# A change to a kernel

A Trainium2 kernel in Tile. Each change is traced through the code before it is run; then its result is given, and at the end why.

## The inputs

From the reference program:

~~~python
D_MODEL = 1024
BATCH = 1
SEQ = 512
DEPTH = 2
HEAD_DIM = 64
ROPE_THETA = 10000.0
EPS = 1e-6
NEG = -1e30
D_FF = 4 * D_MODEL
N_MEM = 256
MEM_HEADS = 4
NSA_HEADS = 12
NSA_KV_HEADS = 3
NSA_GQA = NSA_HEADS // NSA_KV_HEADS
CMP_BLOCK = 32
CMP_STRIDE = 16
CMP_HIDDEN = 256
SEL_BLOCK = 64
SEL_TOPK = 16
WINDOW = 512
NSA_Q_BLOCK = 32
SEL_FORCE = 1e9
DIL_PATTERNS = ((128, 1), (512, 4), (2048, 16))
N_DIL_GROUPS = 3
DIL_SLOTS = 8
DIL_Q_BLOCK = 64
N_A_LAYERS = DEPTH // 2
N_B_LAYERS = DEPTH - N_A_LAYERS
MEM_W = MEM_HEADS * HEAD_DIM
A_Q = NSA_HEADS * HEAD_DIM
A_KV = NSA_KV_HEADS * HEAD_DIM
A_GATES = 3 * NSA_HEADS
A_IN = A_Q + 6 * A_KV + MEM_W + A_GATES
A_OUT = A_Q + MEM_W
A_SPLITS = (A_Q, A_Q + A_KV, A_Q + 2 * A_KV, A_Q + 3 * A_KV, A_Q + 4 * A_KV, A_Q + 5 * A_KV, A_Q + 6 * A_KV, A_Q + 6 * A_KV + MEM_W)
B_Q = N_DIL_GROUPS * DIL_SLOTS * HEAD_DIM
B_IN = B_Q + MEM_W
B_OUT = DIL_SLOTS * HEAD_DIM + MEM_W
SHARED_KV = 2 * DIL_SLOTS * HEAD_DIM
~~~

The reference program's inputs, by name, type and shape:

~~~text
x: float32 [1, 512, 1024]
mem: float32 [1, 256, 1024]
attn_norm: float32 [2, 1024]
mlp_norm: float32 [2, 1024]
w_up: float32 [2, 1024, 4096]
w_down: float32 [2, 4096, 1024]
mem_norm: float32 [2, 1024]
w_mem_kv: float32 [2, 1024, 512]
mem_q_norm: float32 [2, 64]
mem_k_norm: float32 [2, 64]
a_w_in: float32 [1, 1024, 2212]
a_w_out: float32 [1, 1024, 1024]
a_q_norm: float32 [1, 64]
a_k_norm: float32 [1, 3, 64]
a_cmp_pos: float32 [1, 2, 32, 64]
a_cmp_w1: float32 [1, 2, 2048, 256]
a_cmp_b1: float32 [1, 2, 256]
a_cmp_w2: float32 [1, 2, 256, 64]
a_cmp_b2: float32 [1, 2, 64]
kv_norm: float32 [1024]
w_kv_shared: float32 [1024, 1024]
kv_k_norm: float32 [64]
b_w_in: float32 [1, 1024, 1792]
b_w_out: float32 [1, 768, 1024]
b_q_norm: float32 [1, 3, 64]
~~~

## The kernel

This version passes the check below. Parts that the changes do not touch are left out, as marked.

~~~python
from contextlib import ExitStack
import numpy as np
import concourse.bass as bass
import concourse.tile as tile
from concourse import mybir
F32 = mybir.dt.float32
F32R = mybir.dt.float32r
AF = mybir.ActivationFunctionType
ALU = mybir.AluOpType
AX = mybir.AxisListType
P = 128
D = 1024
S = 512
NB = 4
KT = 8
HD = 64
EPS = 1e-6
NMEM = 256
NEGM = -1e30
GV = ["attn0", "mlp0", "kv", "attn1", "mlp1", "mem0", "mem1"]
GR = ["aq", "ak1", "ak2", "ak0", "mq0", "mk0", "mq1", "mk1", "kk", "bq0", "bq1", "bq2", "b2k", "b2v"]
def bcast(ap, dim, n):
    a = [list(x) for x in ap.ap]
    a.insert(dim, [0, n])
    return bass.AP(tensor=ap.tensor, offset=ap.offset, ap=a)
def kpair(ki, hl):
    return ki[:, hl : hl + 2, :].rearrange("p t d -> p (t d)")
class K:
    def __init__(self, ctx, tc, ins, out):
# ... lines 30 to 50 stand in the diff
        nc = self.nc
        p = t.shape[0]
        shp = list(t.shape)
        ln = self.t("sm", shp)
        y0 = self.t("sm", shp)
        a = self.t("sm", shp)
        nc.scalar.activation(ln, t, AF.Ln)
        nc.scalar.activation(y0, ln, AF.Exp, scale=-0.5)
        nc.vector.tensor_tensor(out=a, in0=y0, in1=y0, op=ALU.mult)
        nc.vector.scalar_tensor_tensor(out=a, in0=a, scalar=-0.5, in1=t, op0=ALU.mult, op1=ALU.mult)
        nc.vector.scalar_tensor_tensor(out=out, in0=a, scalar=1.5, in1=y0, op0=ALU.add, op1=ALU.mult)
    def wload(self, src, lo="v"):
        nc = self.nc
        n = src.shape[-1]
        st = self.t("st", [P, n])
        nc.sync.dma_start(st, src)
        w = self.t("w", [P, 2, n], F32R)
        nc.scalar.activation(w[:, 0, :], st, AF.Copy)
        e = nc.vector if lo == "v" else nc.gpsimd
        e.tensor_tensor(out=w[:, 1, :], in0=st, in1=w[:, 0, :], op=ALU.subtract)
        return w
    def mm3(self, ps, lh, rh, start, stop):
        mm = self.nc.tensor.matmul
        mm(ps, lh[0], rh[0], start=start, stop=False)
        mm(ps, lh[0], rh[1], start=False, stop=False)
        mm(ps, lh[1], rh[0], start=False, stop=stop)
    def gcol(self, gname):
        g = self.t("gcur", [P, HD])
        self.nc.gpsimd.dma_start(g[:, 0:KT], self.ins["gv"][GV.index(gname)])
        return g
# ... lines 81 to 83 left out
        self.nc.gpsimd.dma_start(g, bass.AP(tensor=src.tensor, offset=src.offset, ap=[[0, P], [1, n * HD]]))
        return g
    def part(self, dst, src, g):
        nc = self.nc
        nc.scalar.activation(dst[:, 0], src, AF.Copy, scale=g)
        nc.vector.scalar_tensor_tensor(
            out=dst[:, 1], in0=src, scalar=g, in1=dst[:, 0], op0=ALU.mult, op1=ALU.subtract
        )
    def xg(self, x, gname):
        g = self.gcol(gname)
        out = []
        for k in range(KT):
            a = self.t("act", [P, 2, S], F32R)
            self.part(a, x[k], g[:, k : k + 1])
            out.append(a)
        return out
    def split(self, dst, src, hi="a"):
        nc = self.nc
        if hi == "a":
            nc.scalar.activation(dst[:, 0], src, AF.Copy)
# ... lines 104 to 129 stand in the diff
        nc.gpsimd.dma_start(self.cs, ins["cs"])
        self.ccm = self.c("ccm", [P, NB, 32])
        nc.gpsimd.dma_start(self.ccm, ins["ccm"])
        self.zc = self.c("zc", [P, 1])
        nc.gpsimd.dma_start(self.zc, ins["zc"])
        self.idr = self.c("idr", [P, P], F32R)
        nc.vector.tensor_copy(self.idr, self.idf)
        self.onr = self.c("onr", [P, P], F32R)
        o = self.t("tmp", [P, P])
        nc.vector.memset(o, 1.0)
        nc.vector.tensor_copy(self.onr, o)
        self.bm0 = self.c("bm0", [P, 256], F32R)
        self.bm12 = self.c("bm12", [P, 2, P], F32R)
# ... lines 143 to 148 left out
    def stats_bcast(self, want):
        nc = self.nc
        ps = self.ps(self.pO, [P, S])
        for k in range(KT):
            q = self.t("raw", [P, S])
            nc.scalar.activation(q, self.x[k], AF.Square)
            s = self.t("act", [P, 2, S], F32R)
            nc.vector.tensor_copy(s[:, 0, :], q)
            nc.gpsimd.tensor_tensor(out=s[:, 1, :], in0=q, in1=s[:, 0, :], op=ALU.subtract)
            nc.tensor.matmul(ps, self.onr, s[:, 0, :], start=k == 0, stop=False)
            nc.tensor.matmul(ps, self.onr, s[:, 1, :], start=False, stop=k == KT - 1)
        t = self.t("raw", [P, S])
        nc.vector.tensor_scalar(out=t, in0=ps, scalar1=1.0 / D, scalar2=EPS, op0=ALU.mult, op1=ALU.add)
        if want == "R2":
            r2 = self.t("raw", [P, S])
            nc.vector.reciprocal(out=r2, in_=t)
            return r2
        pt = self.ps(self.pT, [P, NB, 32])
        for b in range(NB):
            nc.tensor.transpose(pt[:, b, :], t[0:32, b * P : (b + 1) * P], self.idf[0:32, 0:32])
        return self.rcols(pt[:, :, 0])
# ... lines 170 to 179 left out
    def stats_rows(self, src, n):
# ... lines 181 to 183 left out
        for b in range(n):
            st = self.t("st", [P, D])
# ... lines 186 to 189 left out
    def normf(self, raw, nh, e, post=None):
# ... lines 191 to 201 left out
    def rope(self, G, cs):
        e = self.nc.gpsimd
        p, nh, _ = G.shape
        B = self.t("tmp", [p, nh, HD])
        h4 = lambda a: a.rearrange("p h (t d) -> p h t d", t=2)
        cb = lambda j: bcast(bcast(cs[:, j, :], 1, 2), 1, nh)
# ... lines 208 to 211 left out
    def mem_kv(self, l):
        nc, ins = self.nc, self.ins
        r, e = self.stats_rows(ins["mem"], 2)
        g = self.gcol(f"mem{l}")
        tiles = []
        for j in range(2):
            st = self.t("st", [P, 4, NMEM])
            nc.sync.dma_start(st, ins["memT"][j])
            for jj in range(2):
                a = self.t("act", [P, 2, 2, NMEM], F32R)
                for q in range(2):
                    k = j * 4 + jj * 2 + q
                    self.part(a[:, :, q, :], st[:, jj * 2 + q, :], g[:, k : k + 1])
                tiles.append(a)
        kf = self.t("memf", [P, 2, 2, 256])
        def evac(b, ps):
            nc.scalar.activation(kf[:, b, 1, :], ps[:, 256:512], AF.Copy, scale=r[:, b : b + 1])
            f = self.normf(ps[:, 0:256], 4, e[:, b : b + 1])
            nc.vector.tensor_tensor(
                out=kf[:, b, 0, :].rearrange("p (h d) -> p h d", d=HD),
                in0=ps[:, 0:256].rearrange("p (h d) -> p h d", d=HD), in1=bcast(f, 2, HD), op=ALU.mult,
            )
        stat = lambda k, b: [tiles[k // 2][:, h, k % 2, b * P : (b + 1) * P] for h in (0, 1)]
        self.proj(None, ins["w_mem"][l], 512, evac, blocks=2, stat=stat)
        return kf
    def mem_attn(self, l, kf, xg, wsrc, e):
        nc = self.nc
        q4 = [self.t("q4", [P, 2, S], F32R) for _ in range(2)]
        gq = self.grow(f"mq{l}")
        nc.vector.tensor_scalar(out=gq, in0=gq, scalar1=HD**-0.5, scalar2=None, op0=ALU.mult)
        def evac(b, ps):
            f = self.normf(ps, 4, e[:, b : b + 1])
            G = self.t("tmp", [P, 4, HD])
            nc.vector.tensor_tensor(
                out=G, in0=ps.rearrange("p (h d) -> p h d", d=HD), in1=bcast(gq[:, 0], 1, 4), op=ALU.mult
            )
            blk = slice(b * P, (b + 1) * P)
            self.q_out(G, f, [q4[0][:, :, blk], q4[1][:, :, blk]])
        self.proj(xg, wsrc, 256, evac, per=4)
        gk = self.grow(f"mk{l}", tag="gcur")
        kk = [self.t("k4", [P, 4, NMEM], F32R) for _ in range(2)]
        for b in range(2):
# ... lines 254 to 257 left out
            ki = self.t("qki", [P, 4, 3, HD], F32R)
# ... lines 259 to 265 left out
        for pr in range(2):
            O = self.ps(self.pO, [P, S])
            pTs = []
            for hp in range(2):
                h = pr * 2 + hp
                pT = self.t("pt4", [P, 2, S])
                for ih in range(2):
                    Sp = self.ps(self.pS, [P, 2, NMEM])
# ... lines 274 to 280 left out
                    p, sm = self.soft(Sp, 2, NMEM)
# ... lines 282 to 298 left out
            oT = self.t("act", [P, 2, S], F32R)
            self.split(oT, O)
            outs.append(oT)
        return outs
    def ksplit(self, ki, src):
        nc = self.nc
        nc.vector.tensor_copy(ki[:, :, 0, :], src)
        nc.vector.tensor_copy(ki[:, :, 2, :], src)
        nc.vector.tensor_tensor(out=ki[:, :, 1, :], in0=src, in1=ki[:, :, 0, :], op=ALU.subtract)
    def soft(self, Sp, nb, n):
        nc = self.nc
# ... lines 310 to 316 stand in the diff
    def pscale(self, p, c):
        self.nc.gpsimd.tensor_scalar(out=p, in0=p, scalar1=c, scalar2=1.0, op0=ALU.mult, op1=ALU.mult)
    def evT(self, dst, src):
        self.n += 1
        if self.n % 2:
            self.nc.vector.tensor_copy(dst, src)
        else:
            self.nc.scalar.activation(dst, src, AF.Copy)
    def q_out(self, t, f, dsts):
# ... lines 326 to 332 left out
        for j in range(0, nq, 4):
            n = min(4, nq - j)
            pt = self.ps(self.pT, [P, n, P])
            for h in range(n):
                nc.tensor.transpose(pt[:, h, :].bitcast(F32R), qi[:, j + h].rearrange("p t d -> p (t d)"), self.idr)
            for h in range(0, n, 2):
                d = dsts[(j + h) // 2]
                if callable(d):
                    d(pt[:, h : h + 2, :])
                else:
# ... lines 343 to 356 stand in the diff
        for b in range(NB):
            t = raw0[b]
            nc.vector.tensor_scalar(
                out=gt[:, b, :], in0=t[:, 384:420], scalar1=nr[:, b : b + 1], scalar2=80.0, op0=ALU.mult, op1=ALU.min
            )
            nc.scalar.activation(gt[:, b, :], gt[:, b, :], AF.Exp)
# ... lines 363 to 381 stand in the diff
        nc.gpsimd.dma_start(csc, ins["csc"])
        kc2s = [self.t("w", [P, 3 * S + 16]) for _ in range(2)]
        for kc2 in kc2s:
            nc.vector.memset(kc2[:, 3 * S - 1 :], 0.0)
        for j in range(3):
            pt = self.ps(self.pT, [P, S])
            for b in range(NB):
                nc.tensor.transpose(pt[:, b * P : (b + 1) * P], raw0[b][:, j * P : (j + 1) * P], self.idf)
# ... lines 390 to 395 left out
        for which in range(2):
            kc2 = kc2s[which]
            ps = self.ps(self.pacc, [96, 256])
            ws = [self.wload(ins["w_c1"][which, j]) for j in range(4)]
            for j in range(4):
                tbf = self.t("tmp", [P, 4, 96])
                src = bass.AP(
                    tensor=kc2.tensor, offset=kc2[:, 8 * j :].offset,
                    ap=[list(kc2.ap[0]), [2, 4], [S, 3], [16, 32]],
                )
                pj = pos[:, which, 4 * j : 4 * j + 4]
                nc.vector.tensor_tensor(
# ... lines 408 to 414 stand in the diff
                        ps, [tb[:, h, i, :] for h in (0, 1)],
                        [ws[j][:, h, i * 256 : (i + 1) * 256] for h in (0, 1)],
                        j == 0 and i == 0, j == 3 and i == 3,
                    )
            b1 = self.t("tmp", [96, 256])
            src = ins["b_c1"]
            nc.gpsimd.dma_start(b1, bass.AP(tensor=src.tensor, offset=src.offset + 256 * which, ap=[[0, 96], [1, 256]]))
            u = self.t("raw", [96, 256])
            nc.vector.tensor_tensor(out=u, in0=ps, in1=b1, op=ALU.add)
# ... lines 424 to 442 left out
            if which == 0:
# ... lines 444 to 449 left out
                G = self.t("tmp", [96, 1, HD])
# ... lines 451 to 454 left out
                ki = self.t("ki", [96, 1, 3, HD], F32R)
                self.ksplit(ki, G)
                pt = self.ps(self.pT, [P, 2, 96])
                for hl in (0, 1):
                    nc.tensor.transpose(pt[:, hl, :].bitcast(F32R), kpair(ki[:, 0], hl), self.idr[0:96, 0:96])
                nc.vector.tensor_copy(KC, pt)
            else:
# ... lines 462 to 477 stand in the diff
        v = self.t("x", [P, NB, 2, HD])
        gn = self.grow("aq", 3)
        nc.vector.tensor_scalar(out=gn[:, 0], in0=gn[:, 0], scalar1=HD**-0.5, scalar2=None, op0=ALU.mult)
        def evac(b, ps):
            nc.scalar.activation(v[:, b].rearrange("p a d -> p (a d)"), ps[:, 384:512], AF.Copy, scale=r[:, b : b + 1])
            f = self.normf(ps[:, 0:384], 6, e[:, b : b + 1])
            h6 = ps[:, 0:384].rearrange("p (h d) -> p h d", d=HD)
            t = self.t("tmp", [P, 6, HD])
            nc.vector.tensor_tensor(out=t[:, 0:4], in0=h6[:, 0:4], in1=bcast(gn[:, 0], 1, 4), op=ALU.mult)
            nc.vector.tensor_tensor(out=t[:, 4:6], in0=h6[:, 4:6], in1=gn[:, 1:3], op=ALU.mult)
            self.rope(t, self.cs[:, b])
            blk = slice(b * P, (b + 1) * P)
            self.q_out(t, f, [q4[0][:, :, blk], q4[1][:, :, blk]])
            ki = self.t("ki", [P, 2, 3, HD], F32R)
            self.ksplit(ki, t[:, 4:6])
            pt = self.ps(self.pT, [P, 2, 2, P])
            for hl in (0, 1):
                for br in (0, 1):
# ... lines 496 to 503 stand in the diff
            for h in range(4):
                for hl in (0, 1):
                    nc.tensor.matmul(
                        Sc[:, h, :], q4[h // 2][:, h % 2, i * P : (i + 1) * P], KC[:, hl, g * 32 : (g + 1) * 32],
                        start=hl == 0, stop=hl == 1,
                    )
            s = self.t("tmp", [P, 4, 32])
            nc.vector.tensor_tensor(out=s, in0=Sc, in1=bcast(self.ccm[:, i, :], 1, 4), op=ALU.add)
# ... lines 512 to 518 left out
            gc = gt[:, i, :].rearrange("p (h b) -> p h b", b=3)[:, 4 * g : 4 * g + 4, 0]
            if i == 0:
                nc.vector.scalar_tensor_tensor(out=z, in0=z, scalar=self.zc, in1=gc, op0=ALU.mult, op1=ALU.mult)
            else:
                nc.vector.tensor_tensor(out=z, in0=z, in1=gc, op=ALU.mult)
            nc.gpsimd.tensor_tensor(out=s, in0=s, in1=bcast(z, 2, 32), op=ALU.mult)
            nc.tensor.transpose(pc[:, i * P : (i + 1) * P], s.rearrange("p h c -> p (h c)"), self.idf)
        nc.vector.tensor_copy(pcT, pc)
# ... lines 527 to 533 stand in the diff
                nj = 2 * half + 2
                for br in range(2):
                    for j in range(nj):
                        o = P if j == nj - 1 else 0
# ... lines 538 to 546 stand in the diff
        return outs
    def half_a(self, g, h, q, kk, half, gt):
        nc = self.nc
        if half == 0:
            t = self.t("pt4", [P, 2, 2, 256])
            out = [t[:, 0], t[:, 1]]
        else:
            out = [self.t("pt4", [P, 4, 256]) for _ in range(2)]
        for ii in range(2):
            i = half * 2 + ii
            n = (i + 1) * P
            blk = slice(i * P, (i + 1) * P)
            sm = self.t("sm2", [P, 2])
            if i <= 1:
                Sp = self.ps(self.pS, [P, 2, n])
# ... lines 562 to 564 left out
                Sb = [Sp[:, 0, :], Sp[:, 1, :]]
                nm = self.t("sm", [P, 2])
                nc.vector.tensor_reduce(out=nm, in_=Sp, axis=AX.X, op=ALU.max, negate=True)
                nms = [nm[:, 0:1], nm[:, 1:2]]
            else:
                Sb, nms = [], []
                for br in range(2):
                    Sp = self.ps(self.pS, [P, n])
                    for hl in (0, 1):
                        nc.tensor.matmul(Sp, q[:, blk], kk[hl][:, br, 0:n], start=hl == 0, stop=False)
                    nc.tensor.matmul(Sp[:, blk], self.idr, self.cm, start=False, stop=True)
                    nm = self.t("sm", [P, 1])
# ... lines 577 to 667 stand in the diff
                rw = ps[:, hf * 256 : (hf + 1) * 256]
                f = self.normf(rw, 4, e[:, b : b + 1])
                kh = kt[:, hf * 4 : hf * 4 + 4]
                nc.vector.tensor_tensor(
                    out=kh, in0=rw.rearrange("p (h d) -> p h d", d=HD), in1=bcast(gk[:, 0], 1, 4), op=ALU.mult
# ... lines 673 to 687 stand in the diff
        nc.vector.tensor_scalar(out=gq, in0=gq, scalar1=HD**-0.5, scalar2=None, op0=ALU.mult)
        def evac(b, ps):
            f = self.normf(ps, 6, e[:, b : b + 1])
            t = self.t("tmp", [P, 6, HD])
            nc.vector.tensor_tensor(
                out=t.rearrange("p (g s) d -> p g s d", s=2), in0=ps.rearrange("p (g s d) -> p g s d", s=2, d=HD),
                in1=bcast(gq, 2, 2), op=ALU.mult,
# ... lines 695 to 707 stand in the diff
            ki = self.t("ki", [P, 2, 3, HD], F32R)
            self.ksplit(ki, kn[b][:, 2 * sp : 2 * sp + 2, :])
            pt = self.ps(self.pT, [P, 2, 2, P])
            for s in range(2):
                for hl in (0, 1):
# ... lines 713 to 728 stand in the diff
        O1 = self.ps(self.pO, [P, S])
# ... lines 730 to 787 stand in the diff
            for s in range(2):
                nc.tensor.matmul(
                    O0[s * 64 : s * 64 + 64, j * P : j * P + n], vn[:, j, s * HD : (s + 1) * HD], pT0[s][:, j, 0:n],
                    start=j == 0, stop=j == NB - 1,
                )
        for r in range(4):
            for s in range(2):
                nc.tensor.matmul(
                    O1[s * 64 : s * 64 + 64, r * P : (r + 1) * P], vp[:, r, s * HD : (s + 1) * HD], pT1[s][:, r, :],
                    start=True, stop=True,
                )
        pt = self.ps(self.pT, [4, S])
# ... lines 800 to 806 stand in the diff
        s0 = self.t("stt", [P, NB, 4])
        nc.vector.tensor_copy(s0, pt)
        m = self.t("sm", [P, NB, 2])
        nc.vector.tensor_tensor(out=m, in0=s0[:, :, 0:2], in1=st1[:, :, 0:2], op=ALU.min)
        ee = self.t("sm", [P, 2, NB, 2])
        nc.vector.tensor_tensor(out=ee[:, 0], in0=m, in1=s0[:, :, 0:2], op=ALU.subtract)
        nc.vector.tensor_tensor(out=ee[:, 1], in0=m, in1=st1[:, :, 0:2], op=ALU.subtract)
        nc.scalar.activation(ee, ee, AF.Exp)
# ... lines 815 to 824 left out
        pt = self.ps(self.pT, [8, S])
# ... lines 826 to 829 left out
        rows = self.t("raw", [8, S], F32R)
        nc.vector.tensor_copy(rows, pt)
        acc = self.t("raw", [P, S])
        for w_, O in enumerate((O0, O1)):
            pc = self.ps(self.pT, [P, S])
            nc.tensor.matmul(pc, self.sel[:, w_, :], rows, start=True, stop=True)
            cb = self.t("raw", [P, S])
# ... lines 837 to 855 stand in the diff
        k = K(ctx, tc, ins, out)
        nc = tc.nc
        xd = k.dram.tile([KT, P, S], F32, name="xd")
        k.setup()
        k.layer_a()
        if stop != "a":
            k.mlp(0, xd)
# ... lines 863 to 869 left out
def constants():
    c = {}
    c["ident"] = np.eye(P, dtype=np.float32)
    q, kk = np.arange(P)[:, None], np.arange(P)[None, :]
    neg = lambda ok: np.where(ok, 0.0, NEGM).astype(np.float32)
    caus = neg(kk <= q)
    t = np.arange(S).reshape(NB, P).T[:, :, None]
    blk = np.arange(32)[None, None, :]
# ... lines 878 to 888 stand in the diff
            for s in range(2):
                sel[part * 4 + w * 2 + s, w, s * 64 : s * 64 + 64] = 1.0
    c["sel"] = sel
    inv = (10000.0 ** (-np.arange(32) / 32.0)).astype(np.float32)
    def cs(pos):
        ang = (pos.astype(np.float32)[:, None] * inv[None, :]).astype(np.float32).astype(np.float64)
        return np.stack([np.cos(ang), np.sin(ang)], axis=1).astype(np.float32)
    c["cs"] = np.ascontiguousarray(cs(np.arange(S)).reshape(NB, P, 2, 32).transpose(1, 0, 2, 3))
    c["csc"] = np.tile(cs(np.arange(32) * 16 + 31), (3, 1, 1))
    return c
def layout(inp):
# ... lines 900 to 908 left out
    gv = [a["attn_norm"][0], a["mlp_norm"][0], a["kv_norm"], a["attn_norm"][1], a["mlp_norm"][1],
# ... lines 910 to 922 left out
    q, kc, vc, ks, vs, kw, vw, qm, gl = np.split(wa, np.cumsum([768, 192, 192, 192, 192, 192, 192, 256])[:], axis=1)
    o["w_a0"] = ktiles(np.concatenate([kc, vc, gl], axis=1), 2)
# ... lines 925 to 929 left out
    o["w_am"] = ktiles(qm, 4)
    o["w_ao"] = mtiles(a["a_w_out"][0])
# ... lines 932 to 937 left out
    o["w_kv"] = np.stack([ktiles(wk[:, :512], 2), ktiles(wk[:, 512:], 2)])
    wb = a["b_w_in"][0]
    wq = wb[:, :1536].reshape(D, 3, 4, 2, HD)
    o["w_bq"] = np.stack([ktiles(ca(wq[:, :, s]).reshape(D, 384), 2) for s in range(4)])
    o["w_bm"] = ktiles(ca(wb[:, 1536:]), 4)
    o["w_bo"] = mtiles(a["b_w_out"][0])
# ... lines 944 to 953 left out
    ins = {
        k: nc.dram_tensor(f"in_{k}_dram", v.shape, mybir.dt.from_np(v.dtype), kind="ExternalInput").ap()
        for k, v in arrays.items()
    }
# ... lines 958 to 963 left out
~~~

## The check

Each version is built for the chip and then run in the instruction-level simulator with its race detector on. The run must end, and the outputs must be finite and agree with the reference within bounds. A version can fail by a data race, a semaphore race, a deadlock, NaN or inf, wrong values, a read of memory that it has not written, or a refusal by the build. The simulator fills memory that was never written with NaN and refuses most reads of bytes that still belong to an earlier tile. Tile gives a tile its slot at its first write; tiles of one tag take their slots in the order in which the code first writes them, while other ready work may be reordered; a deadlock over slots is found when the kernel is built.

## Change 1, to the kernel above

~~~diff
--- before.py
+++ after.py
@@ -30,21 +30,22 @@
         self.tc, self.nc, self.ins, self.out = tc, tc.nc, ins, out
         ps = lambda n, b: ctx.enter_context(tc.tile_pool(name=n, bufs=b, space=bass.MemoryType.PSUM))
         sb = lambda n, b: ctx.enter_context(tc.tile_pool(name=n, bufs=b))
-        self.pacc, self.pS, self.pT, self.pO = ps("acc", 2), ps("ps", 2), ps("pt", 2), ps("po", 2)
+        self.pacc, self.pS, self.pT, self.pO = ps("acc", 1), ps("ps", 3), ps("pt", 2), ps("po", 2)
         self.one = sb("one", 1)
         self.sb = sb("sb", 1)
         self.dram = ctx.enter_context(tc.tile_pool(name="dram", bufs=1, space=bass.MemoryType.DRAM))
         self.n = 0
+        self.lab = "s"
     BUFS = dict(
-        act=12, st=2, w=5, k4=4, q4=3, pt4=3, p4=2, raw=3, tmp=4, qki=2, ki=2, x=8, sm=10, sm2=6, memf=1,
-        gcur=1, gain=2, stt=4,
+        act=12, st=3, w=5, k4=4, q4=3, pt4=3, p2=6, raw=3, tmp=4, qki=2, ki=2, x=8, sm=10, sm2=6, memf=1,
+        gcur=1, gain=2, stt=4, vcb=1,
     )
     def t(self, tag, shape, dt=F32):
         self.n += 1
-        return self.sb.tile(shape, dt, name=f"{tag}_{self.n}", tag=tag, bufs=self.BUFS[tag])
+        return self.sb.tile(shape, dt, name=f"{self.lab}_{tag}_{self.n}", tag=tag, bufs=self.BUFS[tag])
     def ps(self, pool, shape, dt=F32):
         self.n += 1
-        return pool.tile(shape, dt, name=f"ps{self.n}", tag=pool.name)
+        return pool.tile(shape, dt, name=f"{self.lab}_{pool.name}_{self.n}", tag=pool.name)
     def c(self, name, shape, dt=F32):
         return self.one.tile(shape, dt, name=name)
     def rsqrt(self, t, out, n):
@@ -104,26 +105,44 @@
         else:
             nc.vector.tensor_copy(dst[:, 0], src)
         nc.vector.tensor_tensor(out=dst[:, 1], in0=src, in1=dst[:, 0], op=ALU.subtract)
-    def proj(self, xg, wsrc, n, evac, blocks=NB, per=2, stat=None):
-        ws = [self.wload(wsrc[j]) for j in range(KT // per)]
+    def proj(self, xg, wsrc, n, evac, blocks=NB, per=2, stat=None, wide=False, pool=None, lo="v"):
+        ws = []
+        if not stat:
+            stat = lambda k, b: [xg[k][:, h, b * P : (b + 1) * P] for h in (0, 1)]
+        def step(ps, k, b):
+            w = ws[k // per]
+            o = (k % per) * n
+            self.mm3(ps, stat(k, b), [w[:, h, o : o + n] for h in (0, 1)], k == 0, k == KT - 1)
+        if wide:
+            banks = [self.ps(self.pacc if b == 0 else self.pS, [P, n]) for b in range(blocks)]
+            for k in range(KT):
+                if k % per == 0:
+                    ws.append(self.wload(wsrc[k // per]))
+                for b in range(blocks):
+                    step(banks[b], k, b)
+            for b in range(blocks):
+                evac(b, banks[b])
+            return
+        for j in range(KT // per):
+            ws.append(self.wload(wsrc[j], lo[j % len(lo)]))
         for b in range(blocks):
-            ps = self.ps(self.pacc, [P, n])
+            ps = self.ps(pool or self.pacc, [P, n])
             for k in range(KT):
-                w = ws[k // per]
-                o = (k % per) * n
-                if stat:
-                    lh = stat(k, b)
-                else:
-                    lh = [xg[k][:, h, b * P : (b + 1) * P] for h in (0, 1)]
-                self.mm3(ps, lh, [w[:, h, o : o + n] for h in (0, 1)], k == 0, k == KT - 1)
+                step(ps, k, b)
             evac(b, ps)
     def setup(self):
         nc, ins = self.nc, self.ins
+        nc.scalar.preload_act_table_set("natural_log_exp_and_others")
         self.x = []
+        g = self.gcol("attn0")
+        self.xg0 = []
         for k in range(KT):
             x = self.t("x", [P, S])
-            nc.sync.dma_start(x, ins["xT"][k])
-            self.x.append(x)
+            nc.scalar.dma_start(x, ins["xT"][k])
+            a = self.t("act", [P, 2, S], F32R)
+            self.part(a, x, g[:, k : k + 1])
+            self.xg0.append(a)
+        self.x = [None] * KT
         self.idf = self.c("idf", [P, P])
         nc.gpsimd.dma_start(self.idf, ins["ident"])
         self.cs = self.c("cs", [P, NB, 2, 32])
@@ -310,7 +329,7 @@
         nm = self.t("sm", [P, nb])
         sm = self.t("sm2", [P, nb])
         nc.vector.tensor_reduce(out=nm, in_=Sp, axis=AX.X, op=ALU.max, negate=True)
-        p = self.t("p4", [P, nb, n])
+        p = self.t("p2", [P, nb, n])
         for b in range(nb):
             nc.scalar.activation(p[:, b, :], Sp[:, b, :], AF.Exp, bias=nm[:, b : b + 1], accum_out=sm[:, b : b + 1])
         return p, sm
@@ -343,14 +362,14 @@
                     nc.scalar.activation(d, pt[:, h : h + 2, :], AF.Copy)
     def layer_a(self):
         nc, ins = self.nc, self.ins
-        xg = self.xg(self.x, "attn0")
+        xg = self.xg0
         gt = self.c("gt", [P, NB, 36])
         raw0 = []
         def evac0(b, ps):
             t = self.t("x", [P, 420])
             nc.scalar.activation(t, ps, AF.Copy)
             raw0.append(t)
-        self.proj(xg, ins["w_a0"], 420, evac0)
+        self.proj(xg, ins["w_a0"], 420, evac0, wide=True)
         r, e = self.stats_rows(ins["xn"], NB)
         nr = self.c("nr", [P, NB])
         nc.vector.tensor_scalar(out=nr, in0=r, scalar1=-1.0, scalar2=None, op0=ALU.mult)
@@ -363,19 +382,23 @@
             nc.vector.tensor_scalar(out=gt[:, b, :], in0=gt[:, b, :], scalar1=1.0, scalar2=None, op0=ALU.add)
             nc.vector.reciprocal(out=gt[:, b, :], in_=gt[:, b, :])
             nc.scalar.activation(t[:, 0:384], t[:, 0:384], AF.Copy, scale=r[:, b : b + 1])
-        KC, VCB = self.compress(raw0)
-        kf = self.mem_kv(0)
-        om = self.mem_attn(0, kf, xg, ins["w_am"], e)
+        ga = self.proj_a(0, xg, r, e, self.pS)
+        KC, vc = self.compress(raw0)
         oT = []
         for g in range(3):
-            oT += self.group_a(g, xg, r, e, KC, VCB, gt)
+            oT += self.attn_a(g, *ga, KC, vc, gt)
+            if g < 2:
+                ga = self.proj_a(g + 1, xg, r, e, lo="gv")
+            if g == 0:
+                kf = self.mem_kv(0)
+        oT += self.mem_attn(0, kf, xg, ins["w_am"], e)
+        self.outpart(oT[:4], ins["w_ao"], ins["xT"], 0)
         self.kf1 = self.mem_kv(1)
-        self.outproj(oT + om, ins["w_ao"], ins["xT"])
+        self.outpart(oT[4:], ins["w_ao"], None, 4)
     def compress(self, raw0):
         nc, ins = self.nc, self.ins
         KC = self.c("KC", [P, 2, 96], F32R)
-        VCB = self.c("VCB", [P, 3, 2, P])
-        nc.vector.memset(VCB, 0.0)
+        vc = self.c("vc", [96, HD])
         pos = self.c("cpos", [P, 2, 16])
         nc.gpsimd.dma_start(pos, ins["cpos"])
         csc = self.c("csc", [96, 2, 32])
@@ -408,7 +431,7 @@
                     out=tbf.rearrange("p i (g c) -> p i g c", c=32), in0=src,
                     in1=bcast(bcast(pj, 2, 32), 2, 3), op=ALU.add,
                 )
-                tb = self.t("p4", [P, 2, 4, 96], F32R)
+                tb = self.t("pt4", [P, 2, 4, 96], F32R)
                 self.split(tb, tbf, "v")
                 for i in range(4):
                     self.mm3(
@@ -462,16 +485,9 @@
                 ps = self.ps(self.pacc, [96, HD])
                 for kt in range(2):
                     self.mm3(ps, [gT[:, h, kt, :] for h in (0, 1)], [w2[:, h, kt, :] for h in (0, 1)], kt == 0, kt == 1)
-                vc = self.t("sm2", [96, HD])
                 nc.vector.tensor_tensor(out=vc, in0=ps, in1=b2, op=ALU.add)
-                for g in range(3):
-                    for q in range(4):
-                        nc.scalar.activation(
-                            VCB[32 * q : 32 * q + 32, g, q // 2, (q % 2) * HD : (q % 2 + 1) * HD],
-                            vc[32 * g : 32 * g + 32, :], AF.Copy,
-                        )
-        return KC, VCB
-    def group_a(self, g, xg, r, e, KC, VCB, gt):
+        return KC, vc
+    def proj_a(self, g, xg, r, e, pool=None, lo="v"):
         nc, ins = self.nc, self.ins
         q4 = [self.t("q4", [P, 2, S], F32R) for _ in range(2)]
         kk = [self.t("k4", [P, 2, S], F32R) for _ in range(2)]
@@ -496,8 +512,17 @@
                     nc.tensor.transpose(pt[:, hl, br, :].bitcast(F32R), kpair(ki[:, br], hl), self.idr)
             for hl in (0, 1):
                 nc.vector.tensor_copy(kk[hl][:, :, blk], pt[:, hl])
-        self.proj(xg, ins["w_ag"][g], 512, evac)
-        pc = self.ps(self.pO, [P, S])
+        self.proj(xg, ins["w_ag"][g], 512, evac, pool=pool, lo=lo)
+        return q4, kk, v
+    def attn_a(self, g, q4, kk, v, KC, vc, gt):
+        nc = self.nc
+        VCB = self.t("vcb", [P, 2, P])
+        nc.gpsimd.memset(VCB, 0.0)
+        for q in range(4):
+            nc.scalar.activation(
+                VCB[32 * q : 32 * q + 32, q // 2, (q % 2) * HD : (q % 2 + 1) * HD], vc[32 * g : 32 * g + 32, :], AF.Copy
+            )
+        pc = self.ps(self.pT, [P, S])
         pcT = self.t("x", [P, S])
         for i in range(NB):
             Sc = self.ps(self.pS, [P, 4, 32])
@@ -527,7 +552,6 @@
         outs = []
         for pr in range(2):
             O = self.ps(self.pO, [P, S])
-            nc.tensor.matmul(O, VCB[:, g, pr, :], pcT, start=True, stop=False)
             for half in range(2):
                 pTs = [self.half_a(g, pr * 2 + hp, q4[pr][:, hp, :], kk, half, gt) for hp in range(2)]
                 q0 = half * 256
@@ -538,9 +562,9 @@
                         for hp in range(2):
                             nc.tensor.matmul(
                                 O[hp * 64 : hp * 64 + 64, q0 + o : q0 + 256], v[:, j, br, :],
-                                pTs[hp][br][:, j, o:256], start=False,
-                                stop=br == 1 and j == nj - 1 and half == 1,
+                                pTs[hp][br][:, j, o:256], start=half == 0 and br == 0 and j == 0, stop=False,
                             )
+            nc.tensor.matmul(O, VCB[:, pr, :], pcT, start=False, stop=True)
             oT = self.t("act", [P, 2, S], F32R)
             self.split(oT, O)
             outs.append(oT)
@@ -577,91 +601,101 @@
                     nc.vector.tensor_reduce(out=nm, in_=Sp, axis=AX.X, op=ALU.max, negate=True)
                     Sb.append(Sp)
                     nms.append(nm)
-            p = self.t("p4", [P, 2, n])
+            if i <= 1:
+                pp = self.t("p2", [P, 2, n])
+                p = [pp[:, 0, :], pp[:, 1, :]]
+            else:
+                p = [self.t("p2", [P, n]) for _ in range(2)]
             for br in range(2):
-                nc.scalar.activation(p[:, br, :], Sb[br], AF.Exp, bias=nms[br], accum_out=sm[:, br : br + 1])
+                nc.scalar.activation(p[br], Sb[br], AF.Exp, bias=nms[br], accum_out=sm[:, br : br + 1])
             c = self.t("sm", [P, 2])
             nc.vector.reciprocal(out=c, in_=sm)
             o = (4 * g + h) * 3 + 1
             nc.vector.tensor_tensor(out=c, in0=c, in1=gt[:, i, o : o + 2], op=ALU.mult)
             for br in range(2):
-                self.pscale(p[:, br, :], c[:, br : br + 1])
+                self.pscale(p[br], c[:, br : br + 1])
             if i <= 1:
                 pt = self.ps(self.pT, [P, 2, i + 1, P])
                 for br in range(2):
                     for j in range(i + 1):
-                        nc.tensor.transpose(pt[:, br, j, :], p[:, br, j * P : (j + 1) * P], self.idf)
+                        nc.tensor.transpose(pt[:, br, j, :], p[br][:, j * P : (j + 1) * P], self.idf)
                 self.evT(t[:, :, 0 : i + 1, ii * P : (ii + 1) * P], pt)
             else:
                 for br in range(2):
                     pt = self.ps(self.pT, [P, i + 1, P])
                     for j in range(i + 1):
-                        nc.tensor.transpose(pt[:, j, :], p[:, br, j * P : (j + 1) * P], self.idf)
+                        nc.tensor.transpose(pt[:, j, :], p[br][:, j * P : (j + 1) * P], self.idf)
                     self.evT(out[br][:, 0 : i + 1, ii * P : (ii + 1) * P], pt)
         return out
-    def outproj(self, oT, wsrc, xsrc):
+    def outpart(self, oT, wsrc, xsrc, k0):
         nc = self.nc
         nk = len(oT)
         for m in range(KT):
-            w = self.wload(wsrc[m])
-            ps = self.ps(self.pacc, [P, S])
+            w = self.wload(wsrc[m][:, k0 * P : (k0 + nk) * P])
+            ps = self.ps(self.pacc if xsrc is not None else self.pS, [P, S])
             for k in range(nk):
                 self.mm3(
                     ps, [w[:, h, k * P : (k + 1) * P] for h in (0, 1)], [oT[k][:, h, :] for h in (0, 1)],
                     k == 0, k == nk - 1,
                 )
-            xo = self.t("st", [P, S])
-            nc.sync.dma_start(xo, xsrc[m])
-            self.x[m] = self.t("x", [P, S])
+            if xsrc is not None:
+                xo = self.t("st", [P, S])
+                nc.sync.dma_start(xo, xsrc[m])
+                self.x[m] = self.t("x", [P, S])
+            else:
+                xo = self.x[m]
             nc.vector.tensor_tensor(out=self.x[m], in0=ps, in1=xo, op=ALU.add)
     A_TAGS = ["k4", "k4", "k4", "k4", "q4", "q4", "pt4", "pt4"]
     def mlp(self, l, dst):
         nc, ins = self.nc, self.ins
         xg = self.xg(self.x, f"mlp{l}")
-        r2 = self.stats_bcast("R2")
+        r2 = None
         for q in range(4):
             a = []
             for j in range(8):
                 w = self.wload(ins["w_up"][l, q * 8 + j], "vg"[j % 2])
-                ps = self.ps(self.pacc, [P, S])
+                ps = self.ps(self.pS, [P, S])
                 for k in range(KT):
                     self.mm3(
                         ps, [w[:, h, k * P : (k + 1) * P] for h in (0, 1)], [xg[k][:, h, :] for h in (0, 1)],
                         k == 0, k == KT - 1,
                     )
-                u = self.t("p4", [P, 2, S])
-                nc.scalar.activation(u[:, 0, :], ps, AF.Relu)
-                nc.vector.scalar_tensor_tensor(
-                    out=u[:, 1, :], in0=ps, scalar=0.0, in1=u[:, 0, :], op0=ALU.max, op1=ALU.mult
-                )
+                u = self.t("p2", [P, S])
+                nc.scalar.activation(u, ps, AF.Relu)
+                nc.vector.scalar_tensor_tensor(out=u, in0=ps, scalar=0.0, in1=u, op0=ALU.max, op1=ALU.mult)
                 t = self.t(self.A_TAGS[j], [P, 2, S], F32R)
-                self.split(t, u[:, 1, :], "v")
+                self.split(t, u, "v")
                 a.append(t)
+                if r2 is None:
+                    r2 = self.stats_bcast("R2")
             for m in range(KT):
                 w = self.wload(ins["w_dn"][l, q * 8 + m], "vg"[m % 2])
-                ps = self.ps(self.pacc, [P, S])
+                ps = self.ps(self.pS, [P, S])
                 for j in range(8):
                     self.mm3(
                         ps, [w[:, h, j * P : (j + 1) * P] for h in (0, 1)], [a[j][:, h, :] for h in (0, 1)],
                         j == 0, j == 7,
                     )
-                y = self.t("tmp", [P, S])
+                y = self.t("p2", [P, S])
                 nc.vector.tensor_tensor(out=y, in0=ps, in1=r2, op=ALU.mult)
                 nc.vector.tensor_tensor(out=self.x[m], in0=self.x[m], in1=y, op=ALU.add)
                 if q == 3:
                     nc.sync.dma_start(dst[m], self.x[m])
     def layer_b(self, xd):
         nc, ins = self.nc, self.ins
-        r, e = self.stats_bcast("col")
         xk = self.xg(self.x, "kv")
+        st = []
         vd = self.dram.tile([S, 512], F32, name="vd")
         def evac_v(b, ps):
             t = self.t("raw", [P, 512])
-            nc.scalar.activation(t, ps, AF.Copy, scale=r[:, b : b + 1])
+            nc.scalar.activation(t, ps, AF.Copy, scale=st[0][:, b : b + 1])
             nc.gpsimd.dma_start(vd[b * P : (b + 1) * P, :], t)
         kn = []
         gk = self.grow("kk")
         def evac_k(b, ps):
+            if not st:
+                st.extend(self.stats_bcast("col"))
+            e = st[1]
             kt = self.t("x", [P, 8, HD])
             kn.append(kt)
             for hf in range(2):
@@ -673,15 +707,22 @@
                 )
                 self.rope(kh, self.cs[:, b])
                 nc.vector.tensor_tensor(out=kh, in0=kh, in1=bcast(f, 2, HD), op=ALU.mult)
-        self.proj(xk, ins["w_kv"][0], 512, evac_k)
-        self.proj(xk, ins["w_kv"][1], 512, evac_v)
+        self.proj(xk, ins["w_kv"][0], 512, evac_k, pool=self.pS)
+        self.proj(xk, ins["w_kv"][1], 512, evac_v, pool=self.pS)
         xg = self.xg(self.x, "attn1")
-        om = self.mem_attn(1, self.kf1, xg, ins["w_bm"], e)
-        oT = [self.pair_b(sp, xg, e, kn, vd) for sp in range(4)]
-        self.outproj(oT + om, ins["w_bo"], xd)
+        e = st[1]
+        oT = []
+        pb = self.proj_b(0, xg, e)
+        for sp in range(4):
+            oT.append(self.attn_b(sp, pb, kn, vd))
+            if sp < 3:
+                pb = self.proj_b(sp + 1, xg, e)
+        oT += self.mem_attn(1, self.kf1, xg, ins["w_bm"], e)
+        self.outpart(oT[:3], ins["w_bo"], xd, 0)
+        self.outpart(oT[3:], ins["w_bo"], None, 3)
     def perm(self, ap):
-        return ap.rearrange("p (a b r) -> p r b a", r=4, b=4)
-    def pair_b(self, sp, xg, e, kn, vd):
+        return ap.rearrange("p (u r) -> p r u", r=4)
+    def proj_b(self, sp, xg, e):
         nc, ins = self.nc, self.ins
         q4 = [self.t("q4", [P, 2, S], F32R) for _ in range(3)]
         gq = self.grow("bq0", 3)
@@ -695,13 +736,13 @@
             )
             self.rope(t, self.cs[:, b])
             def permuted(q):
-                def put(pt):
-                    for s in range(2):
-                        d = q[:, s, :].rearrange("p (r b a) -> p r b a", b=4, a=32)[:, :, :, 8 * b : 8 * b + 8]
-                        nc.vector.tensor_copy(d, self.perm(pt[:, s, :]))
-                return put
+                d = q.rearrange("p s (r u) -> p s r u", r=4)[:, :, :, 32 * b : 32 * b + 32]
+                return lambda pt: nc.vector.tensor_copy(d, pt.rearrange("p s (u r) -> p s r u", r=4))
             self.q_out(t, f, [q4[0][:, :, b * P : (b + 1) * P], permuted(q4[1]), permuted(q4[2])])
-        self.proj(xg, ins["w_bq"][sp], 384, evac)
+        self.proj(xg, ins["w_bq"][sp], 384, evac, pool=self.pS if sp == 0 else None, lo="gv")
+        return q4
+    def attn_b(self, sp, q4, kn, vd):
+        nc = self.nc
         kn4 = [self.t("k4", [P, 2, S], F32R) for _ in range(2)]
         kp4 = [self.t("k4", [P, 2, S], F32R) for _ in range(2)]
         for b in range(NB):
@@ -713,16 +754,13 @@
                     nc.tensor.transpose(pt[:, s, hl, :].bitcast(F32R), kpair(ki[:, s], hl), self.idr)
             for s in range(2):
                 nc.scalar.activation(kn4[s][:, :, b * P : (b + 1) * P], pt[:, s], AF.Copy)
-                for hl in (0, 1):
-                    d = kp4[s][:, hl, :].rearrange("p (r b a) -> p r b a", b=4, a=32)[:, :, :, 8 * b : 8 * b + 8]
-                    nc.vector.tensor_copy(d, self.perm(pt[:, s, hl, :]))
+                d = kp4[s].rearrange("p t (r u) -> p t r u", r=4)[:, :, :, 32 * b : 32 * b + 32]
+                nc.vector.tensor_copy(d, pt[:, s].rearrange("p t (u r) -> p t r u", r=4))
         vn = self.t("x", [P, NB, P])
         cols = slice(sp * P, (sp + 1) * P)
         nc.sync.dma_start(vn, vd[:, cols].rearrange("(b p) c -> p b c", p=P))
         vp = self.t("x", [P, NB, P])
-        vr = vd[:, cols].rearrange("(a b r) c -> b a r c", r=4, b=4)
-        for b in range(4):
-            nc.sync.dma_start(vp[b * 32 : (b + 1) * 32], vr[b])
+        nc.sync.dma_start(vp, vd[:, cols].rearrange("(u r) c -> u r c", r=4))
         st0 = self.t("stt", [P, NB, 4])
         st1 = self.t("stt", [P, NB, 4])
         O0 = self.ps(self.pO, [P, S])
@@ -730,58 +768,70 @@
         pT0, pT1 = [], []
         for s in range(2):
             t0 = self.t("pt4", [P, NB, 256])
-            for i in range(NB):
-                j0 = max(i - 1, 0)
-                n = (i - j0 + 1) * P
-                Sp = self.ps(self.pS, [P, n])
-                for hl in (0, 1):
-                    nc.tensor.matmul(
-                        Sp, q4[0][:, s, i * P : (i + 1) * P], kn4[s][:, hl, j0 * P : j0 * P + n],
-                        start=hl == 0, stop=False,
+            t0f = t0.rearrange("p j q -> p (j q)")
+            for ih in range(2):
+                sizes = [P, 256] if ih == 0 else [256, 256]
+                Sp = self.ps(self.pS, [P, sum(sizes)])
+                o = 0
+                for ii in range(2):
+                    i, n = 2 * ih + ii, sizes[ii]
+                    for hl in (0, 1):
+                        nc.tensor.matmul(
+                            Sp[:, o : o + n], q4[0][:, s, i * P : (i + 1) * P],
+                            kn4[s][:, hl, (i + 1) * P - n : (i + 1) * P], start=ii == 0 and hl == 0, stop=False,
+                        )
+                    nc.tensor.matmul(Sp[:, o : o + n], self.idr, self.bm0[:, 256 - n :], start=False, stop=ii == 1)
+                    o += n
+                nm = st0[:, 2 * ih : 2 * ih + 2, s]
+                if ih:
+                    nc.vector.tensor_reduce(
+                        out=nm, in_=Sp.rearrange("p (i k) -> p i k", i=2), axis=AX.X, op=ALU.max, negate=True
                     )
-                nc.tensor.matmul(Sp, self.idr, self.bm0[:, 256 - n :], start=False, stop=True)
-                p = self.t("p4", [P, n])
-                nc.vector.tensor_reduce(out=st0[:, i, s : s + 1], in_=Sp, axis=AX.X, op=ALU.max, negate=True)
-                nc.scalar.activation(
-                    p, Sp, AF.Exp, bias=st0[:, i, s : s + 1], accum_out=st0[:, i, 2 + s : 3 + s]
-                )
-                pt = self.ps(self.pT, [P, n // P, P])
-                for jj in range(n // P):
-                    nc.tensor.transpose(pt[:, jj, :], p[:, jj * P : (jj + 1) * P], self.idf)
-                if i == 0:
-                    self.evT(t0[:, 0, 0:P], pt[:, 0, :])
                 else:
-                    d = bass.AP(
-                        tensor=t0.tensor, offset=t0[:, i - 1, P:].offset,
-                        ap=[list(t0.ap[0]), [P, 2], [1, P]],
+                    nc.vector.tensor_reduce(out=nm[:, 0:1], in_=Sp[:, 0:P], axis=AX.X, op=ALU.max, negate=True)
+                    nc.vector.tensor_reduce(out=nm[:, 1:2], in_=Sp[:, P:], axis=AX.X, op=ALU.max, negate=True)
+                p = self.t("p2", [P, sum(sizes)])
+                o = 0
+                for ii in range(2):
+                    i, n = 2 * ih + ii, sizes[ii]
+                    nc.scalar.activation(
+                        p[:, o : o + n], Sp[:, o : o + n], AF.Exp, bias=nm[:, ii : ii + 1],
+                        accum_out=st0[:, i, 2 + s : 3 + s],
                     )
-                    self.evT(d, pt)
+                    o += n
+                pt = self.ps(self.pT, [P, o])
+                for jj in range(o // P):
+                    nc.tensor.transpose(pt[:, jj * P : (jj + 1) * P], p[:, jj * P : (jj + 1) * P], self.idf)
+                self.evT(t0f[:, ih * 384 : ih * 384 + o], pt)
             pT0.append(t0)
             t1 = self.t("pt4", [P, NB, P])
-            for r in range(4):
-                blk = slice(r * P, (r + 1) * P)
-                Sp = self.ps(self.pS, [P, 2, P])
-                for g in range(2):
-                    for hl in (0, 1):
-                        nc.tensor.matmul(
-                            Sp[:, g, :], q4[1 + g][:, s, blk], kp4[s][:, hl, blk],
-                            start=g == 0 and hl == 0, stop=False
-                        )
-                nc.tensor.matmul(Sp, self.idr, self.bm12, start=False, stop=True)
-                p = self.t("p4", [P, 2, P])
+            pt = self.ps(self.pT, [P, NB, P])
+            for rh in range(2):
+                Sp = self.ps(self.pS, [P, 2, 2, P])
+                for rr in range(2):
+                    blk = slice((2 * rh + rr) * P, (2 * rh + rr + 1) * P)
+                    for g in range(2):
+                        for hl in (0, 1):
+                            nc.tensor.matmul(
+                                Sp[:, rr, g, :], q4[1 + g][:, s, blk], kp4[s][:, hl, blk],
+                                start=rr == 0 and g == 0 and hl == 0, stop=False,
+                            )
+                nc.tensor.matmul(Sp, self.idr, bcast(self.bm12, 1, 2), start=False, stop=True)
+                nm = st1[:, 2 * rh : 2 * rh + 2, s]
                 nc.vector.tensor_reduce(
-                    out=st1[:, r, s : s + 1], in_=Sp.rearrange("p g k -> p (g k)"), axis=AX.X, op=ALU.max, negate=True
+                    out=nm, in_=Sp.rearrange("p r g k -> p r (g k)"), axis=AX.X, op=ALU.max, negate=True
                 )
-                nc.scalar.activation(
-                    p.rearrange("p g k -> p (g k)"), Sp.rearrange("p g k -> p (g k)"), AF.Exp,
-                    bias=st1[:, r, s : s + 1], accum_out=st1[:, r, 2 + s : 3 + s],
-                )
-                nc.gpsimd.tensor_tensor(out=p[:, 0, :], in0=p[:, 0, :], in1=p[:, 1, :], op=ALU.add)
-                if r % 2 == 0:
-                    pt = self.ps(self.pT, [P, 2, P])
-                nc.tensor.transpose(pt[:, r % 2, :], p[:, 0, :], self.idf)
-                if r % 2:
-                    self.evT(t1[:, r - 1 : r + 1, :], pt)
+                p = self.t("p2", [P, 2, 2, P])
+                for rr in range(2):
+                    r = 2 * rh + rr
+                    nc.scalar.activation(
+                        p[:, rr].rearrange("p g k -> p (g k)"), Sp[:, rr].rearrange("p g k -> p (g k)"), AF.Exp,
+                        bias=nm[:, rr : rr + 1], accum_out=st1[:, r, 2 + s : 3 + s],
+                    )
+                nc.gpsimd.tensor_tensor(out=p[:, :, 0, :], in0=p[:, :, 0, :], in1=p[:, :, 1, :], op=ALU.add)
+                for rr in range(2):
+                    nc.tensor.transpose(pt[:, 2 * rh + rr, :], p[:, rr, 0, :], self.idf)
+            self.evT(t1, pt)
             pT1.append(t1)
         for j in (0, 2, 1, 3):
             n = min(2, NB - j) * P
@@ -800,7 +850,7 @@
         for b in range(NB):
             nc.tensor.transpose(pt[:, b * P : (b + 1) * P], st0[:, b, :], self.idf)
         row = self.t("raw", [4, S])
-        nc.vector.tensor_copy(row.rearrange("p (r b a) -> p r b a", b=4, a=32), self.perm(pt))
+        nc.vector.tensor_copy(row.rearrange("p (r u) -> p r u", r=4), self.perm(pt))
         pt = self.ps(self.pT, [P, NB, 4])
         for r_ in range(NB):
             nc.tensor.transpose(pt[:, r_, :], row[:, r_ * P : (r_ + 1) * P], self.idf[0:4, 0:4])
@@ -837,19 +887,17 @@
             nc.scalar.activation(cb, pc, AF.Copy)
             if w_ == 0:
                 nc.vector.tensor_tensor(
-                    out=acc.rearrange("p (r b a) -> p r b a", b=4, a=32), in0=self.perm(O),
-                    in1=cb.rearrange("p (r b a) -> p r b a", b=4, a=32), op=ALU.mult,
+                    out=acc.rearrange("p (r u) -> p r u", r=4), in0=self.perm(O),
+                    in1=cb.rearrange("p (r u) -> p r u", r=4), op=ALU.mult,
                 )
             else:
                 nc.vector.tensor_tensor(out=cb, in0=O, in1=cb, op=ALU.mult)
                 nc.vector.tensor_tensor(out=acc, in0=acc, in1=cb, op=ALU.add)
         oT = self.t("act", [P, 2, S], F32R)
-        ap = acc.rearrange("p (r b a) -> p a b r", b=4, a=32)
-        nc.vector.tensor_copy(oT[:, 0, :].rearrange("p (a b r) -> p a b r", b=4, r=4), ap)
-        nc.vector.tensor_tensor(
-            out=oT[:, 1, :].rearrange("p (a b r) -> p a b r", b=4, r=4), in0=ap,
-            in1=oT[:, 0, :].rearrange("p (a b r) -> p a b r", b=4, r=4), op=ALU.subtract,
-        )
+        ap = acc.rearrange("p (r u) -> p u r", r=4)
+        nat = lambda a: a.rearrange("p (u r) -> p u r", r=4)
+        nc.vector.tensor_copy(nat(oT[:, 0, :]), ap)
+        nc.vector.tensor_tensor(out=nat(oT[:, 1, :]), in0=ap, in1=nat(oT[:, 0, :]), op=ALU.subtract)
         return oT
 def build(tc, ins, out, stop=None):
     with ExitStack() as ctx:
@@ -878,11 +926,8 @@
     c["ccm"] = neg((16 * blk + 31 <= t) & (blk < 31))
     c["zc"] = (np.arange(P)[:, None] >= 31).astype(np.float32)
     c["bm0"] = np.concatenate([neg(kk >= q), caus], axis=1)
-    b_, a_ = np.arange(P) // 32, np.arange(P) % 32
-    tt = 4 * b_ + 16 * a_
-    ok1 = tt[None, :] <= tt[:, None]
-    ok2 = ok1 & (b_[None, :] == b_[:, None])
-    c["bm12"] = np.stack([neg(ok1), neg(ok2)], axis=1)
+    ok2 = (kk <= q) & (kk % 4 == q % 4)
+    c["bm12"] = np.stack([caus, neg(ok2)], axis=1)
     sel = np.zeros((8, 2, P), np.float32)
     for w in range(2):
         for part in range(2):
~~~

### Trace

1. The diff, in its order.
 - Pools: `pacc` goes from 2 to 1, `pS` from 2 to 3; `pT` and `pO` stay at 2. `st` goes to 3, `p4` is replaced by `p2=6`, `vcb=1` is new. `act=12`, `w=5`, `q4=3` and `k4=4` stay. Names gain `lab`.
 - `proj`: options `wide`, `pool` and `lo`.
 - `setup`: table preload, x loads on the scalar queue, eight `act` tiles made there as `xg0`.
 - `soft`: tag `p2`.
 - `layer_a`: wide first projection, `proj_a`/`attn_a` split, `mem_kv(0)` moved after group 0, `mem_attn` moved last, output projection in two parts.
 - `compress`: `vc` becomes a constant, `tb` takes `pt4`.
 - `attn_a`: `VCB` per group, `pc` in `pT`, the VCB matmul last in the O group.
 - `half_a`: `p2` tiles.
 - `outpart`; `mlp` on `pS`, with late r2.
 - `layer_b`: late statistics, `proj_b`/`attn_b`, new permutation, paired score blocks, masks rebuilt to match.

2. PSUM size. 1 + 3 + 2 + 2 = 8 banks, which is all of them. The wide projection takes one `pacc` and three `pS` tiles, [128, 420] fp32 = 1680 bytes each. Each bank has its own group, with start at k=0 and stop at k=7. Tiles come in the order bank 0 to 3 and need no fifth bank before evacuation. This closes on `banks = [self.ps(self.pacc if b == 0 else self.pS, [P, n]) ...]`.

3. SBUF space, in bytes per partition: act 49152, st 12288, w 40960, k4 16384, q4 12288, pt4 12288, p2 12288, raw 6144, tmp 6144 (the 2048-byte `y` left it), qki 6144, ki 3072, x 16384, memf 4096, gain 1536, vcb 1024, small tags about 3330. That makes about 203500. The visible constants (idf, idr, onr 512 each; cs, bm0, bm12, sel 1024 each; ccm 512, gt 576, KC 768, vc, csc, cpos and columns) add about 8700, giving about 212200. The Trainium skill's SBUF page puts usable space at about 208 KiB, 212992. It fits on the printed lines, with little left; omitted constants cannot be counted.

4. O accumulation in `attn_a`. Does moving the start flag lose a partial sum? At half 0, br 0, j 0, o=0, each hp issues start=True on its own 64 partitions, columns 0:256. The PSUM page says such a matmul clears the bits of the bank for the quadrants it writes, so hp=0 clears quadrants 0-1 and hp=1 clears 2-3. Half 1, j=0 writes 256:512 with clear bits and overwrites. The last matmul `VCB[:, pr, :], pcT` adds over all 512 columns, every bit by then set. No sum is lost.

5. `VCB`: `nc.gpsimd.memset(VCB, 0.0)` covers all of it before the four scalar copies, partition starts 0/32/64/96 on both sides. `vc` is written in `compress` at which=1, before `attn_a(0)`. GpSimd touches SBUF only here. Closed.

6. Slots of `act` in `layer_a`. `setup` writes 8 `xg0` tiles. Their last reader is `mem_attn(0, kf, xg, ...)`, and `proj_a(2)` reads them too. `attn_a(0)` creates two more, `oT = self.t("act", [P, 2, S], F32R)` for pr=0 and 1, read first by `outpart(oT[:4], ...)` near the end. Live: 10 of 12.

7. Next in the code is `proj_a(1)`, which makes no `act` tile, then `mem_kv(0)`. Its loops j=0,1 and jj=0,1 make 4 `act` tiles. Tile 0 takes slot 11, tile 1 slot 12, tile 2 finds none. Total demand is 8 + 2 + 4 = 14. In the old order `mem_kv(0)` ran with only the 8 xg tiles live, and 8 + 4 = 12 fitted.

8. Can a wait for tile 2 end by some other work running ahead? The old code had such excess: 8 xg + 2 om + 2 from group 0 = 12, then group 1's outputs. There group 2's projection did not depend on those outputs. It could run through free `pacc`, `w` and `q4` slots and release xg. So excess alone decides nothing; each way to release a slot has to be followed.

9. First release: tiles 0 and 1 of `mem_kv` itself. `stat` reads `tiles[k // 2]` for k=0..7 in both b=0 and b=1. Tile 0 is free only after b=1, k=1. The call is `self.proj(None, ins["w_mem"][l], 512, evac, blocks=2, stat=stat)`: no `pool`, so each block uses `pacc`, now one slot. Block b=1 gets it after `evac(0, ps)`, which needs b=0's k=7. That needs tile 3, and k=4 already needs tile 2. This way is shut.

10. Second release: xg. It needs `proj_a(2)` and the projection in `mem_attn(0)`. `proj_a(g + 1, xg, r, e, lo="gv")` passes no pool, so it uses `pacc` as well. Tiles of one tag are first written in code order, so its first `pacc` tile comes behind `mem_kv`'s b=0 and b=1. b=0 cannot finish. `mem_attn` stands behind the same single slot. The `w` tag blocks too: `mem_kv` loads four `w` tiles, each read by b=0 and b=1, leaving one of five for the four of `proj_a(2)`. Shut.

11. Third release: group 0's `oT`. Its reader is `outpart(oT[:4], ins["w_ao"], ins["xT"], 0)`, which has xsrc set and picks `self.pacc`, again behind `mem_kv`. It also needs `oT[2]` and `oT[3]`, which are `act` tiles later in order than the stuck tile 2. Shut. The cycle: tile 2 waits for an `act` slot; every holder waits for `pacc` or for b=1; `pacc` waits for tile 2.

12. Does an omitted line alter the count? The readers named in steps 6 to 11 are all printed, and omitted lines could only add `act` tiles or readers, not release xg early. The count stands.

13. Other places, briefly. `bm12` and the `(u r)` permutation agree: index within r is u, so positions are 4u+r; the stride-4 group is causal in u, and the stride-16 group needs u congruent mod 4, which is `kk % 4 == q % 4`. In `attn_b`, `t0f` at ih=0 receives 384 columns (block 0 queries 0, then 0/1 for query 1) and at ih=1 512 from 384, ending at 896 of 1024, the same cells as before. The paired score tiles are 512 fp32, one bank, with one start each.

14. Weighing. The slot cycle in `mem_kv(0)` depends on no timing: the 12 slots, the single `pacc` slot and code order force it on every schedule, and it shows when the kernel is built. Space is tight but fits on the visible sum. The forecast is a deadlock over the `act` and `acc` slots.

Verdict before the run: it deadlocks (chance of passing: 5 in 100).

### Result

The version deadlocked.

~~~text
DeadlockException: Deadlock detected!
Tile s_gcur_978_3715 (needed by I-3716, InstDMACopy from kernel.py::85) is waiting for a slot of tag 'gcur' of pool 'sb' (bufs=1); all of that tag's slots are held by s_gcur_451_1871.
Tile s_vcb_740_2901 (needed by I-2902, InstMemset from kernel.py::520) is waiting for a slot of tag 'vcb' of pool 'sb' (bufs=1); all of that tag's slots are held by s_vcb_483_2002.
Tile s_act_456_1887 (needed by I-1888, InstActivation from kernel.py::89) is waiting for a slot of tag 'act' of pool 'sb' (bufs=12); all of that tag's slots are held by s_act_11_101, s_act_13_106, s_act_15_111, s_act_17_116, s_act_289_1288, s_act_373_1535, s_act_3_81, s_act_453_1875, s_act_454_1880, s_act_5_86, s_act_7_91, s_act_9_96.
Tile s_gain_1481_6753 (needed by I-6754, InstDMACopy from kernel.py::85) is waiting for a slot of tag 'gain' of pool 'sb' (bufs=2); all of that tag's slots are held by s_gain_675_2594, s_gain_929_3490.
Tile s_acc_475_1960 (needed by I-1961, InstMatmult from kernel.py::75) is waiting for a slot of tag 'acc' of pool 'acc' (bufs=1); all of that tag's slots are held by s_acc_467_1918.
Tile s_ps_498_2073 (needed by I-2074, InstMatmult from kernel.py::531) is waiting for a slot of tag 'ps' of pool 'ps' (bufs=3); all of that tag's slots are held by s_ps_486_2010, s_ps_490_2031, s_ps_494_2052.
Tile s_st_682_2612 (needed by I-2613, InstDMACopy from kernel.py::67) is waiting for a slot of tag 'st' of pool 'sb' (bufs=3); all of that tag's slots are held by s_st_455_1885, s_st_678_2602, s_st_680_2607.
Tile s_w_679_2604 (needed by I-2605, InstActivation from kernel.py::69) is waiting for a slot of tag 'w' of pool 'sb' (bufs=5); all of that tag's slots are held by s_w_460_1900, s_w_462_1905, s_w_464_1910, s_w_466_1915, s_w_677_2599.
If the tiles on a line above must be live at the same time, raise bufs= for their tag or give some of them another tag.
  line 1004, in kernel: with tile.TileContext(nc) as tc:
~~~

## Trying a fix

Steps 7 to 11 found it. s_act_456 is tile 2 of mem_kv(0); s_act_289 and s_act_373 are group 0's outputs, s_act_453 and s_act_454 its first two tiles. s_acc_475 is block 1, behind s_acc_467. mem_kv(0) must precede group 0's outputs.

~~~diff
--- before.py
+++ after.py
@@ -385,4 +385,5 @@
         ga = self.proj_a(0, xg, r, e, self.pS)
         KC, vc = self.compress(raw0)
+        kf = self.mem_kv(0)
         oT = []
         for g in range(3):
@@ -390,6 +391,4 @@
             if g < 2:
                 ga = self.proj_a(g + 1, xg, r, e, lo="gv")
-            if g == 0:
-                kf = self.mem_kv(0)
         oT += self.mem_attn(0, kf, xg, ins["w_am"], e)
         self.outpart(oT[:4], ins["w_ao"], ins["xT"], 0)
~~~

Now 8 xg tiles and mem_kv's 4 fill the 12 act slots, and its blocks run before group 0's outputs. After group 1 the count is 8 + 4 = 12. Group 2's outputs then wait for the projection in mem_attn(0), which needs only one q4 slot freed by pr=0; the second pO slot lets pr=1 finish its pT tiles. Space is unchanged but tight, and left-out tags or a fault later in the kernel remain the risk. Chance of passing: 80 in 100.

The patched version passed the check.

The run confirms that the order closes the deadlock, with every count unchanged. The patch cures it, though not run on a chip, and gives up `mem_kv(0)`'s place after group 0. "its blocks run before group 0's outputs" is too strong: tile 0 is free once block 1 has read k=1. "must precede group 0's outputs" is too strong: the message also names a higher bufs= or another tag, where space allows. At `mem_kv(1)` the eight outputs and its four tiles also make 12, so they fit even before `outpart(oT[:4], ...)` releases its four.

## Why change 1 failed

The stated check gives the order: tiles of one tag are first written in code order. A tile keeps its slot until its last use. Before the change `mem_kv(0)` stood ahead of every group, with only the eight xg tiles live, so its four fitted and were freed without any later output. The `gcur`, `vcb`, `gain`, `ps` and `st` lines are likely consequences.

On a chip. The build stops while the instructions are being ordered, so no program exists and nothing reaches a chip.

The trace in hindsight. The forecast was right, and by the reported cause. Steps 6 and 7 decided it; steps 9 to 11 shut the ways out.

Step 5 is false in "partition starts 0/32/64/96 on both sides": the source `vc[32 * g : 32 * g + 32, :]` starts at 0, 32 or 64, as g ends at 2.

Step 13 is false in "The paired score tiles are 512 fp32": at ih=0 `sizes = [P, 256]` gives 384.

Step 3's sum rested partly on left-out constants; the patched version has the same pools and tags and passed, so space is settled. Step 12's doubt about left-out `act` tiles is settled by the holder list.

To carry over. When a call that holds several tiles of a tag is moved past code that creates long-lived tiles of that tag, recount the live tiles at the new place against bufs, and check whether each holder's release needs a slot of another tag that the stuck call holds, or that it must get first in code order.
